# A change to a kernel

A Trainium2 kernel in raw Bass. Each change is traced through the code before it is run; then its result is given, and at the end why.

## The reference

~~~python
import jax, jax.numpy as jnp
from jax import lax
import numpy as np
D_MODEL = 1024
BATCH = 1
SEQ = 1024
DEPTH = 2
CHUNK = 64
Q_BLOCK = 2 * CHUNK
N_MIXERS = 2
CONV_WIDTH = 3
MIX_WIDTH = D_MODEL
SB_HEADS = 16
SB_HEAD_DIM = MIX_WIDTH // SB_HEADS
N_MEM = 256
MEM_HEADS = 4
MEM_HEAD_DIM = 128
MEM_WIDTH = MEM_HEADS * MEM_HEAD_DIM
IN_WIDTH = 3 * MIX_WIDTH + MEM_WIDTH
OUT_WIDTH = MIX_WIDTH + MEM_WIDTH
D_FF = -(-(8 * D_MODEL) // (3 * 256)) * 256
N_CONV_LAYERS = (DEPTH + N_MIXERS - 1) // N_MIXERS
EPS = 1e-6
kernel_name = "hybrid_shortconv_stickbreaking_memxattn"
def rmsnorm(x, g):
    xf = x.astype(jnp.float32)
    y = xf * lax.rsqrt(jnp.mean(xf * xf, axis=-1, keepdims=True) + EPS)
    return (y * g.astype(jnp.float32)).astype(x.dtype)
def short_conv_mixer(b_gate, c_gate, u, w_conv):
    y = c_gate * u
    y = lax.conv_general_dilated(
        y, w_conv[:, None, :].astype(y.dtype),
        window_strides=(1,),
        padding=[(CONV_WIDTH - 1, 0)],
        dimension_numbers=("NWC", "WIO", "NWC"),
        feature_group_count=y.shape[-1])
    return b_gate * y
def stick_breaking_attention(q, k, v):
    b, h, s, dh = q.shape
    n_blk = s // Q_BLOCK
    scale = dh ** -0.5
    kf = k.astype(jnp.float32)
    vf = v.astype(jnp.float32)
    q_blocks = q.astype(jnp.float32).reshape(b, h, n_blk, Q_BLOCK, dh).transpose(2, 0, 1, 3, 4)
    key_pos = jnp.arange(s)
    def block(args):
        qb, t0 = args
        t = t0 + jnp.arange(Q_BLOCK)
        mask = key_pos[None, :] < t[:, None]
        z = jnp.einsum("bhqd,bhkd->bhqk", qb, kf) * scale
        log_keep = jnp.where(mask, jax.nn.log_sigmoid(-z), 0.0)
        later = lax.cumsum(log_keep, axis=3, reverse=True) - log_keep
        log_a = jax.nn.log_sigmoid(z) + later
        a = jnp.where(mask, jnp.exp(log_a), 0.0)
        return jnp.einsum("bhqk,bhkd->bhqd", a, vf)
    out = lax.map(block, (q_blocks, jnp.arange(n_blk) * Q_BLOCK))
    return out.transpose(1, 2, 0, 3, 4).reshape(b, h, s, dh).astype(q.dtype)
def memory_cross_attention(q, mem_kv, g_q, g_k):
    b, s, _ = q.shape
    m = mem_kv.shape[1]
    k, v = jnp.split(mem_kv, 2, axis=-1)
    qh = rmsnorm(q.reshape(b, s, MEM_HEADS, MEM_HEAD_DIM), g_q)
    kh = rmsnorm(k.reshape(b, m, MEM_HEADS, MEM_HEAD_DIM), g_k)
    vh = v.reshape(b, m, MEM_HEADS, MEM_HEAD_DIM)
    scores = jnp.einsum("bshd,bmhd->bhsm", qh, kh).astype(jnp.float32) * (MEM_HEAD_DIM ** -0.5)
    p = jax.nn.softmax(scores, axis=-1).astype(vh.dtype)
    o = jnp.einsum("bhsm,bmhd->bshd", p, vh)
    return o.reshape(b, s, MEM_WIDTH)
def setup_inputs(seed: int = 0) -> dict:
    key = jax.random.key(seed)
    ks = jax.random.split(key, 13)
    f32 = jnp.float32
    x = jax.random.normal(ks[0], (BATCH, SEQ, D_MODEL), f32)
    mem = jax.random.normal(ks[1], (BATCH, N_MEM, D_MODEL), f32)
    w_in = jax.random.normal(ks[2], (DEPTH, D_MODEL, IN_WIDTH), f32) * D_MODEL ** -0.5
    w_out = jax.random.normal(ks[3], (DEPTH, OUT_WIDTH, D_MODEL), f32) * OUT_WIDTH ** -0.5
    w_mem_kv = jax.random.normal(ks[4], (DEPTH, D_MODEL, 2 * MEM_WIDTH), f32) * D_MODEL ** -0.5
    w_conv = jax.random.normal(ks[5], (N_CONV_LAYERS, CONV_WIDTH, MIX_WIDTH), f32) * CONV_WIDTH ** -0.5
    w_ffn_in = jax.random.normal(ks[6], (DEPTH, D_MODEL, 2 * D_FF), f32) * D_MODEL ** -0.5
    w_ffn_out = jax.random.normal(ks[7], (DEPTH, D_FF, D_MODEL), f32) * D_FF ** -0.5
    g_mix = 1.0 + 0.02 * jax.random.normal(ks[8], (DEPTH, D_MODEL), f32)
    g_mem = 1.0 + 0.02 * jax.random.normal(ks[9], (DEPTH, D_MODEL), f32)
    g_ffn = 1.0 + 0.02 * jax.random.normal(ks[10], (DEPTH, D_MODEL), f32)
    g_q = 1.0 + 0.02 * jax.random.normal(ks[11], (DEPTH, MEM_HEAD_DIM), f32)
    g_k = 1.0 + 0.02 * jax.random.normal(ks[12], (DEPTH, MEM_HEAD_DIM), f32)
    return {"x": x, "mem": mem, "w_in": w_in, "w_out": w_out, "w_mem_kv": w_mem_kv,
            "w_conv": w_conv, "w_ffn_in": w_ffn_in, "w_ffn_out": w_ffn_out,
            "g_mix": g_mix, "g_mem": g_mem, "g_ffn": g_ffn, "g_q": g_q, "g_k": g_k}
def reference(x, mem, w_in, w_out, w_mem_kv, w_conv, w_ffn_in, w_ffn_out,
              g_mix, g_mem, g_ffn, g_q, g_k):
    b, s, _ = x.shape
    for i in range(DEPTH):
        h = rmsnorm(x, g_mix[i])
        proj = h @ w_in[i]
        p0, p1, p2 = jnp.split(proj[..., :3 * MIX_WIDTH], 3, axis=-1)
        q_mem = proj[..., 3 * MIX_WIDTH:]
        if i % N_MIXERS == 0:
            mixed = short_conv_mixer(p0, p1, p2, w_conv[i // N_MIXERS])
        else:
            def heads(t):
                return t.reshape(b, s, SB_HEADS, SB_HEAD_DIM).transpose(0, 2, 1, 3)
            o = stick_breaking_attention(heads(p0), heads(p1), heads(p2))
            mixed = o.transpose(0, 2, 1, 3).reshape(b, s, MIX_WIDTH)
        mem_kv = rmsnorm(mem, g_mem[i]) @ w_mem_kv[i]
        mem_out = memory_cross_attention(q_mem, mem_kv, g_q[i], g_k[i])
        x = x + jnp.concatenate([mixed, mem_out], axis=-1) @ w_out[i]
        h = rmsnorm(x, g_ffn[i])
        gate, up = jnp.split(h @ w_ffn_in[i], 2, axis=-1)
        x = x + (jax.nn.silu(gate) * up) @ w_ffn_out[i]
    return x
_drawn_inputs = setup_inputs
def setup_inputs(seed=0):
    import zlib
    import numpy as np
    out = dict(_drawn_inputs(seed))
    spreads = {}
    factors = {'g_mem': 8.0, 'g_ffn': 3.366, 'g_q': 8.0, 'g_k': 8.0}
    for name, (base, spread) in spreads.items():
        noise = np.random.default_rng([zlib.crc32(name.encode()), seed]).standard_normal(out[name].shape)
        drawn = base * np.exp(spread * noise) if base else spread * noise
        out[name] = __import__('jax').numpy.asarray(drawn.astype(out[name].dtype))
    for name, factor in factors.items():
        out[name] = (out[name] * factor).astype(out[name].dtype)
    return out
~~~

## The kernel

This version passes the check below. Parts that the changes do not touch are left out, as marked.

~~~python
from contextlib import ExitStack
import numpy as np
import concourse.bass as bass
from concourse import mybir
F32 = mybir.dt.float32
F32R = mybir.dt.float32r
ALU = mybir.AluOpType
ACT = mybir.ActivationFunctionType
AX_X = mybir.AxisListType.X
P = 128
SEQ, DM, LAYERS = 1024, 1024, 2
KB = DM // P
HALF = 512
NMEM, MHEADS = 256, 4
SHEAD = 64
# ... lines 16 to 25 left out
ADDS = PRODUCTS * DOWN_PAIRS
# ... lines 27 to 33 stand in the diff
C_LEAD = 4
# ... lines 35 to 76 left out
        at = (DM + b * P, 2 * DM + b * P) if kind == "cu" else (b * P, (b + 1) * P)
# ... lines 78 to 80 left out
def trunk(nc, xT, memT, wpack, vectors, out):
    base = {}
# ... lines 83 to 102 left out
    with ExitStack() as ctx:
# ... lines 104 to 107 left out
        def place(name, shape, dt, offset=None):
            size = 4 * int(np.prod(shape[1:]))
            if offset is None:
                offset = cursor[0]
                cursor[0] += (size + 31) // 32 * 32
            assert offset + size <= arena_bytes, (name, offset, size, arena_bytes)
            return nc.alloc_sbuf_tensor_at(name, shape, dt, offset=arena_start + offset)
        def sem(name):
            return ctx.enter_context(nc.semaphore(name))
# ... lines 117 to 120 left out
        for s in range(WSLOTS):
            slot_at.append(cursor[0])
            raw.append(place(f"raw{s}", [P, UCOLS], F32))
# ... lines 124 to 132 stand in the diff
        taps = place("taps", [P, 3, KB], F32)
        g_heads = place("g_heads", [P, 2, LAYERS], F32)
        g_qk = place("g_qk", [P, LAYERS], F32)
# ... lines 136 to 147 left out
        recip = place("recip", [P, KB], F32)
        eps_r2 = place("eps_r2", [P, KB], F32)
        Z = cursor[0]
# ... lines 151 to 163 stand in the diff
        va_lo = place("va_lo", [P, 2, MHEADS * P], F32R, Z + 52 * K1)
# ... lines 165 to 171 stand in the diff
        k_lo = place("k_lo", [P, MHEADS * NMEM], F32R, Z + 20 * K1)
# ... lines 173 to 177 left out
        ME = Z + 48 * K1 + 32
# ... lines 179 to 197 left out
        c_sum = [x[:, lows[kh], highs[h]] for kh, h in c_at]
        third, first, second = (slot_at[(base["E", 0][0] + j) % WSLOTS] for j in (-1, 0, 1))
        cquads = [place(f"cquads{p}", [P, 4, HALF], F32, at) for p, at in enumerate((ME, third + 4 * K1))]
# ... lines 201 to 217 stand in the diff
                [place(f"me_hi1{h}", [P, SEQ], F32R, Z + at * K1) for h, at in enumerate((8, 12, 20, 24))]
        me_lo = [place(f"me_lo0{h}", [P, SEQ], F32R, Z + (16 + 4 * h) * K1 + 32) for h in range(MHEADS)], \
                [place("me_lo10", [P, SEQ], F32R, Z + 40 * K1)] + \
                [place(f"me_lo1{h}", [P, SEQ], F32R, ME + 4 * h * K1) for h in range(1, MHEADS)]
        piece_at = [place(f"piece{j}", [P, HALF], F32, Z + at * K1) for j, at in
                    enumerate((4, 6, 16, 18, 28, 30, 32, 34, 36, 38))] + \
                   [place(f"piece{10 + j}", [P, HALF], F32, ME + (16 + 2 * j) * K1) for j in range(2)]
# ... lines 225 to 246 left out
        ps = ctx.enter_context(nc.psum_tensor("ps", [P, 8, HALF], F32))
        def banks(b, n=2):
            return ps[:, b:b + n, :].rearrange("p a c -> p (a c)")
# ... lines 250 to 259 left out
        consts_made = sem("consts_made")
        ident_steps = sem("ident_steps")
# ... lines 262 to 270 left out
        acc_added = sem("acc_added")
# ... lines 272 to 278 stand in the diff
        msq_ready = sem("msq_ready")
# ... lines 280 to 284 left out
        mg_lo_ready = sem("mg_lo_ready")
# ... lines 286 to 292 stand in the diff
        ka_lo_ready = sem("ka_lo_ready")
# ... lines 294 to 299 left out
        rqv_ready = sem("rqv_ready")
        rqs_ready = sem("rqs_ready")
        rq_step = sem("rq_step")
        rq_ready = sem("rq_ready")
# ... lines 304 to 316 left out
        csum_step = sem("csum_step")
# ... lines 318 to 325 left out
        x_spilled = sem("x_spilled")
# ... lines 327 to 329 left out
        z_full = sem("z_full")
        keep_ready = sem("keep_ready")
        sig_ready = sem("sig_ready")
        scanned = sem("scanned")
        a_ready = sem("a_ready")
# ... lines 335 to 340 left out
        so_stored = [sem(f"so_stored{p}") for p in range(2)]
# ... lines 342 to 347 stand in the diff
        mx_loaded = sem("mx_loaded")
# ... lines 349 to 388 left out
        SECONDS = [blk for k0, k1, kn in PARTS for blk in range(k1, k1 + kn)]
# ... lines 390 to 399 left out
        def slot(k, h):
# ... lines 401 to 454 left out
        def key_count(r, t):
            return 2 * P * t + (r + 1) * P
# ... lines 457 to 459 left out
        ITEMS, ROWS, CHUNKS = 8, 16, CHUNKS_BEFORE[8]
# ... lines 461 to 468 left out
        for it, counts in enumerate(FILL_LAST):
# ... lines 470 to 477 left out
        for it, counts in enumerate(FILL):
# ... lines 479 to 501 left out
        def _(sp):
            for name, src in vectors:
                dst = {"gain": gain, "taps": taps, "g_heads": g_heads}[name]
# ... lines 505 to 546 left out
            def ffn(i):
                u0, f0, v0 = base["F", i]
                nu = 2 * i + 1
                def load_pair(n, p):
                    dst = quads[i][p][:].rearrange("q a c -> q (a c)")
# ... lines 552 to 562 left out
                def store_sums(c):
# ... lines 564 to 566 left out
                    done = 4 * (len(SECONDS) * i + seconds_before(c))
# ... lines 568 to 679 left out
            for m in range(KB - 2):
                sp.wait_ge(x_added, x_final(LAYERS - 1, m - m % 2, 1))
                sp.dma_start(out[:, m, :], x[:, m, :]).then_inc(out_stored, 16)
            for m, h in ((KB - 2, 0), (KB - 1, 1), (KB - 1, 0), (KB - 2, 1)):
                sp.wait_ge(x_added, x_final(LAYERS - 1, m, h))
                sp.dma_start(out[:, m, ln[h]], x[:, m, ln[h]]).then_inc(out_stored, 16)
# ... lines 686 to 701 stand in the diff
            def add_squares(nu, m):
                for h in range(2):
                    n = 2 * KB * nu + 2 * m + h
                    pool.wait_ge(sq_ready, n + 1)
                    if m > 0:
                        pool.wait_ge(acc_added, n - 1)
                        pool.tensor_tensor(R[:, ln[h]], R[:, ln[h]], squares[nu][:, h, :], ALU.add
                                           ).then_inc(acc_added, 1)
                    else:
                        if nu % 2 == 1:
                            pool.wait_ge(evacuated, base["E", nu // 2][2])
                        pool.tensor_copy(R[:, ln[h]], squares[nu][:, h, :]).then_inc(acc_added, 1)
# ... lines 714 to 723 left out
            for i in range(LAYERS):
# ... lines 725 to 733 left out
                if i % 2 == 0:
                    def part(n, dst, a, b, op):
                        if n > 0:
                            pool.wait_ge(csum_step, n)
# ... lines 738 to 748 stand in the diff
                    def conv_first(p):
# ... lines 750 to 752 left out
                        pool.tensor_tensor(csum[:], cquads[p % 2][:, 1:3, :], cquads[p % 2][:, 0:2, :], ALU.subtract
# ... lines 754 to 781 left out
                if i % 2 == 1:
                    pool.wait_ge(xg_lo_ready, 2 * KB * (2 * i + 1))
                    pool.wait_ge(acc_added, 2 * KB * (2 * i + 1))
                    pool.dma_start(d_x, x[:]).then_inc(x_spilled, 16)
# ... lines 786 to 797 stand in the diff
# ... lines 798 to 803 left out
                            if not last:
# ... lines 805 to 807 left out
                                pool.dma_start(d_mix[bass.ds(hp, 1), rows, toks].rearrange("a p c -> (a p) c"),
                                               o_sum[rows, it % 2, :]).then_inc(so_stored[it % 2], 16)
# ... lines 810 to 855 left out
        def _(act):
# ... lines 857 to 882 left out
            def norm_root(nu):
                act.wait_ge(stat_full, nu + 1)
# ... lines 885 to 894 stand in the diff
                if m % 4 == 0:
                    act.wait_ge(mem_in[m // 4], 16)
                act.activation(mg_hi[0][:, m, :], mem[:, m, :], ACT.Copy, scale=gain[:, 1, 0, m:m + 1]
# ... lines 898 to 942 left out
            for i in range(LAYERS):
# ... lines 944 to 967 left out
                def query_root(h):
                    act.wait_ge(rqv_ready, MHEADS * i + h + 1)
                    act.activation(rq_s[:], rq_v[:], ACT.Sqrt).then_inc(rqs_ready, 1)
# ... lines 971 to 980 left out
                if i == 0:
                    act.wait_ge(xg_lo_ready, 2 * KB)
                    for m in range(KB):
                        act.activation(x[:, m, :], x[:, m, :], ACT.Copy, scale=gain[:, 0, 0, m:m + 1]
                                       ).then_inc(x_scaled, 1)
                    act.wait_ge(kv_stored, 64 * LAYERS)
                for h in range(2):
                    for half in range(2):
# ... lines 989 to 1005 stand in the diff
# ... lines 1006 to 1008 left out
                    act.activation(pT_hi[:, b].rearrange("p a c -> p (a c)"), ps[:, 6 + b, :], ACT.Copy
                                   ).then_inc(pT_hi_ready, 1)
                    for done in ([n - 1] if n > 0 else []) + ([n] if n == BATCHES - 1 else []):
                        act.wait_ge(mo_full, BATCHES * i + done + 1)
                        act.activation(me_f[:, done // 4, done % 4 * 2 * P:(done % 4 + 1) * 2 * P], ps[:, 2, 0:2 * P],
                                       ACT.Copy).then_inc(mo_ready, 1)
                u0, f0, v0 = base["C", i]
                if i % 2 == 0:
# ... lines 1017 to 1047 left out
                    def conv_pair(p):
# ... lines 1049 to 1061 left out
                        act.activation(m1[:, ln[0]], ps[:, xb, :], ACT.Copy).then_inc(c_copied, 1)
# ... lines 1063 to 1073 left out
                        act.activation(m0[:, ln[1]], ps[:, xb, :], ACT.Copy).then_inc(c_copied, 1)
# ... lines 1075 to 1081 stand in the diff
                        granule(q, 0)
# ... lines 1083 to 1087 left out
                else:
                    def sigmoids(row, par, r, t):
# ... lines 1090 to 1097 stand in the diff
                            half = ln[piece % 2]
                            for other in range(1 + piece // 2):
                                for hh in range(2):
                                    slot, rows, twin = head_place(hh, to)
                                    dst = (sq, sk)[piece // 2]
                                    act.activation(dst[twin if other else rows, slot, half], tf[rows, half], ACT.Copy
                                                   ).then_inc(sqk_hi_ready, 1)
                        if piece >= 6:
                            act.wait_ge(vT_full, hp * 2 + (piece - 5))
                            dst = sv[:, to, 4 * (piece - 6):4 * (piece - 5), :, 0:SHEAD]
# ... lines 1108 to 1167 left out
                        mixed_hi(m, h)
# ... lines 1169 to 1176 stand in the diff
                act.wait_ge(me_loaded, 16 * (i + 2))
                for m in range(MHEADS):
                    act.activation(me_hi[i % 2][m][:], me_f[:, m, :], ACT.Copy).then_inc(me_hi_ready, 1)
# ... lines 1180 to 1328 left out
        def _(dve):
            def prep(u, more=0, rounds=0):
# ... lines 1331 to 1334 left out
                dve.tensor_tensor(w_lo[s][:], raw[s][:], fp(w_hi[s][:]), ALU.subtract
                                  ).then_inc(w_lo_ready, 1)
            def split(nu, m, h):
                i, g = nu // 2, 2 * (nu % 2)
                dve.wait_ge(xg_hi_ready, split_count(nu, m, h))
                dve.scalar_tensor_tensor(xg_lo[:, m, ln[h]], x[:, m, ln[h]], gain[:, g, i, m:m + 1],
# ... lines 1341 to 1356 stand in the diff
            dve.wait_ge(consts_in, 48)
            def memory_lo(i):
                for m in range(KB):
                    dve.wait_ge(mg_hi_ready, KB * i + m + 1)
                    dve.scalar_tensor_tensor(mg_lo[i][:, m, :], mem[:, m, :], gain[:, 1, i, m:m + 1],
                                             fp(mg_hi[i][:, m, :]), ALU.mult, ALU.subtract).then_inc(mg_lo_ready, 1)
# ... lines 1363 to 1369 stand in the diff
            dve.reciprocal(mr[:], mrt[:]).then_inc(mr_ready, 1)
# ... lines 1371 to 1374 left out
            def normed_keys(i):
                dve.wait_ge(kspread, i + 1)
# ... lines 1377 to 1384 left out
            for i in range(LAYERS):
# ... lines 1386 to 1402 left out
                for g in range(2):
# ... lines 1404 to 1408 left out
                    for mb in range(2):
                        dve.wait_ge(va_hi_ready, MHEADS * i + 2 * g + mb + 1)
                        cols = slice(g * 2 * P, (g + 1) * 2 * P)
                        dve.scalar_tensor_tensor(
# ... lines 1413 to 1419 stand in the diff
                    normed_keys(LAYERS - 1)
                prep(u0 + 2)
                prep(u0 + 3)
                def query_half(h, half):
                    hd = MHEADS * i + h
                    dve.wait_ge(qsq_ready, 2 * hd + half + 1)
                    dve.tensor_tensor(q_lo[:, h % 2, ln[half]], ps[:, (6 if h == 1 else 0) + half, :],
                                      fp(q_hi[:, h % 2, ln[half]]), ALU.subtract).then_inc(evacuated, 1)
                def query_root(h):
                    hd = MHEADS * i + h
                    dve.wait_ge(qstat_full, hd + 1)
                    if hd > 0:
                        dve.wait_ge(rq_ready, hd)
                    dve.tensor_tensor(rq_v[:], ps[:, 3, 0:KB], eps_r2[:], ALU.add).then_inc(rqv_ready, 1)
                    dve.wait_ge(rqs_ready, hd + 1)
                    y, s0 = rq[:, h % 2, :], 4 * hd
                    dve.reciprocal(y, rq_s[:]).then_inc(rq_step, 1)
                    dve.wait_ge(rq_step, s0 + 1)
                    dve.tensor_tensor(rq_t[:], rq_v[:], y, ALU.mult).then_inc(rq_step, 1)
                    dve.wait_ge(rq_step, s0 + 2)
                    dve.tensor_tensor(rq_t[:], rq_t[:], y, ALU.mult).then_inc(rq_step, 1)
                    dve.wait_ge(rq_step, s0 + 3)
                    dve.tensor_scalar(rq_t[:], rq_t[:], -0.5, 1.5, ALU.mult, ALU.add).then_inc(rq_step, 1)
                    dve.wait_ge(rq_step, s0 + 4)
                    dve.tensor_tensor(y, y, rq_t[:], ALU.mult).then_inc(rq_ready, 1)
                    dve.wait_ge(rq_ready, hd + 1)
# ... lines 1446 to 1458 left out
                def normalize(n):
# ... lines 1460 to 1465 left out
                    dve.tensor_tensor(prob[:, b], prob[:, b], rsums[:, b, :].unsqueeze(2).to_broadcast([P, 2, NMEM]),
                                      ALU.mult).then_inc(prob_ready, 1)
# ... lines 1468 to 1471 left out
                dve.tensor_scalar(eps_r2[:], ps[:, 5, 0:KB], EPS, EPS, ALU.add, ALU.mult).then_inc(eps_ready, 1)
# ... lines 1473 to 1479 stand in the diff
                normalize(0)
                for n in range(BATCHES):
                    b, g = n % 2, BATCHES * i + n
                    if n in (2, 4, 6, 8):
# ... lines 1484 to 1490 stand in the diff
# ... lines 1491 to 1493 left out
                    dve.tensor_tensor(pT_lo[:, b].rearrange("p a c -> p (a c)"), ps[:, 6 + b, :],
                                      fp(pT_hi[:, b].rearrange("p a c -> p (a c)")), ALU.subtract
# ... lines 1496 to 1505 left out
                if i % 2 == 0:
# ... lines 1507 to 1562 left out
                    def conv_pair(p):
                        xb, yb, zb = conv_banks(p)
                        m0, m1 = conv_dst(p)
                        def add(q, dst, b, source):
# ... lines 1567 to 1610 left out
# ... lines 1611 to 1621 stand in the diff
                            dve.wait_ge(bank_full, hp * 3 + (f0 + part + 1))
                        else:
                            dve.wait_ge(w_used, hp * 3 + (u0 + part + 1))
                        if part > 0:
                            dve.wait_ge(sqk_lo_ready, hp * 8 + (4 * part - 2 + 2 * h))
                        if part == 2:
                            dve.wait_ge(sqk_hi_ready, hp * 12 + (8 + 4 * h))
                        if part == 0:
                            dve.scalar_tensor_tensor(tf[:, ln[h]], ps[:, b, :], float(SHEAD) ** -0.5,
                                                     R[:, ln[h]], ALU.mult, ALU.mult).then_inc(evacuated, 1)
                        else:
                            scaled(tf[:, ln[h]], b, h)
                    def lo_part(hp, to, piece):
                        part, half = piece // 2, ln[piece % 2]
                        for hh in range(2):
                            slot, rows, twin = head_place(hh, to)
# ... lines 1638 to 1653 left out
                    def pair(hp, par, last, first=False):
                        for it in range(ITEMS):
# ... lines 1656 to 1672 left out
                            if not (last and it == ITEMS - 1):
                                for r in range(2):
                                    row = hp * ROWS + (2 * (it + 1) + r)
# ... lines 1676 to 1699 left out
                            if last:
                                dst = mx[rows, KB - 1, t * 2 * P:(t + 1) * 2 * P]
                            else:
                                dst = o_sum[rows, it % 2, :]
# ... lines 1704 to 1710 left out
                    for piece in range(6):
# ... lines 1712 to 1714 left out
                        if piece == 2:
                            dve.memset(fp(sk_lo[0][SHEAD:P, :]), 0.0).then_inc(zeros_made, 1)
                            dve.memset(fp(sk_lo[1][0:SHEAD, :]), 0.0).then_inc(zeros_made, 1)
                        if piece < 4:
# ... lines 1719 to 1729 stand in the diff
# ... lines 1730 to 1811 left out
                def fill(dst, n, b0):
# ... lines 1813 to 1911 left out
                def pair(c):
# ... lines 1913 to 1915 left out
                    def add(q, dst, b, source):
# ... lines 1917 to 1986 left out
        def _(pe):
# ... lines 1988 to 2005 left out
            def norm(nu):
                pe.wait_ge(acc_added, 2 * KB * (nu + 1))
# ... lines 2008 to 2017 stand in the diff
                s = u % WSLOTS
                pe.wait_ge(w_lo_ready, u + 1)
                for k in range(KB):
# ... lines 2021 to 2023 left out
                    last = three(ps[:, n, 0:NMEM], w_hi[s][:, c], w_lo[s][:, c], mg_hi[i][:, k, :], mg_lo[i][:, k, :],
# ... lines 2025 to 2031 stand in the diff
# ... lines 2032 to 2036 left out
            for i in range(LAYERS):
# ... lines 2038 to 2040 left out
                for n in range(MHEADS):
# ... lines 2042 to 2049 stand in the diff
                    if i > 0 and g == 1:
# ... lines 2051 to 2069 left out
            for i in range(LAYERS):
                u0, f0, v0 = base["B", i]
                def qstat(h):
                    hd = MHEADS * i + h
                    pe.wait_ge(qsq_ready, 2 * hd + 2)
                    if hd > 0:
                        pe.wait_ge(rqv_ready, hd)
                    for b in range(KB):
                        last = pe.matmul(ps[:, 3, b:b + 1], qsq[:, h % 2, b * P:(b + 1) * P], mean_head[:, 0:1],
                                         start=True, stop=True)
                    last.then_inc(qstat_full, 1)
                def scores(n):
                    h, b, g = n // 4, n % 2, BATCHES * i + n
# ... lines 2083 to 2089 stand in the diff
                    for j in range(2):
# ... lines 2091 to 2131 left out
                    pe.wait_ge(x_added, ADDS * i - 2 * PRODUCTS)
# ... lines 2133 to 2140 stand in the diff
                else:
                    pe.wait_ge(x_added, ADDS * i)
                unit(u0 + 1, 0, lambda h: 6 + h, (None, None))
# ... lines 2144 to 2157 stand in the diff
                    turn_probs(n)
# ... lines 2159 to 2212 left out
                else:
                    def z(row, par, hh, r, t, first):
                        if not first:
                            pe.wait_ge(sig_ready, row - 1)
                        slot = head_place(hh, par)[0]
                        q = slice((2 * t + r) * P, (2 * t + r + 1) * P)
                        n = key_count(r, t)
# ... lines 2220 to 2229 stand in the diff
                        if 0 in ks:
                            if h == 0:
                                pe.wait_ge(w_lo_ready, hp * 3 + (u0 + part + 1))
                            if not first:
                                free = hp * ROWS + (ROWS // 2 * (piece // 3) - ROWS)
                                if piece % 3 == 0:
                                    if piece == 0:
                                        pe.wait_ge(evacuated, hp * 6 + v0)
                                    if piece == 3 or not start:
                                        pe.wait_ge(sig_ready, free)
# ... lines 2240 to 2259 left out
                    def turn(hp, it, c, par, first):
                        n = CHUNKS_BEFORE[it] + c
                        if c == 0:
                            pe.wait_ge(a_ready, hp * ROWS + (2 * it + 2))
                        if not (first and n < 2):
                            pe.wait_ge(aT_lo_ready, hp * CHUNKS + (n - 1))
                        at = ((0, 0), (0, 1), (1, 1)) if c == it % 4 else ((0, 0), (0, 1), (1, 0), (1, 1))
# ... lines 2267 to 2273 stand in the diff
                        pe.wait_ge(aT_lo_ready, hp * CHUNKS + (n + 1))
                        if c == 0 and not (first and it == 0):
                            pe.wait_ge(o_sum_ready, hp * ITEMS + it)
                        for kk in range(2):
                            v = sv[:, par, 2 * c + kk, it // 4, :]
# ... lines 2279 to 2307 left out
                    def pair(hp, par, last, first=False):
                        steps = [0]
                        def fill(n):
# ... lines 2311 to 2319 left out
                        for it in range(ITEMS):
# ... lines 2321 to 2343 left out
                            for c in range(t + 1):
# ... lines 2345 to 2348 left out
                                weighted(hp, it, c, par, first)
                                if c + 2 <= t:
                                    turn(hp, it, c + 2, par, first)
                    for piece in range(2, 6):
                        if piece == 5:
# ... lines 2354 to 2359 stand in the diff
                    for n in range(2):
# ... lines 2361 to 2413 left out
                unit(u0, 0, lambda h: h, (v0 - 3, v0 - 2), first=nu, halves=(0,))
# ... lines 2415 to 2422 stand in the diff
                pe.wait_ge(r_ready, nu + 1)
# ... lines 2424 to 2519 left out
~~~

## The check

Each version is built for the chip and then run in the instruction-level simulator with its race detector on. The run must end, and the outputs must be finite and agree with the reference within bounds. A version can fail by a data race, a semaphore race, a deadlock, NaN or inf, wrong values, a read of memory that it has not written, or a refusal by the build. The simulator fills memory that was never written with NaN and refuses most reads of bytes that still belong to an earlier tile. The race detector takes semaphore waits and drains, with what follows from them, as order. Queue order serves between TensorE's matmuls and transposes, except in the row-tile case below; on another engine it does not order a compute instruction's write after an earlier compute instruction's read, whatever the distance. It also counts as data races, when nothing orders them, two engines on one PSUM bank and 32-partition quadrant, reads included; two matmuls from different row tiles of one tiling mode into one bank and quadrant; and two Pool instructions in which different Q7 cores both read or both write the same 16 partitions, the cores being counted from each operand's start partition. A wait on an engine's compute instruction covers its earlier compute instructions. Most reads of SBUF or PSUM bytes last written under another tensor's name are refused, padding included.

## Change 1, to the kernel above

~~~diff
--- before.py
+++ after.py
@@ -27,7 +27,6 @@
 EPS = 1e-6
 UCOLS = KB * P
 WSLOTS = 3
-MASKED = -1.0e30
 A_UNITS = 2 * MHEADS
 B_UNITS = MHEADS
 C_UNITS = 3 * KB
@@ -124,9 +123,8 @@
             w_hi.append(place(f"w_hi{s}", [P, UCOLS], F32R))
             w_lo.append(place(f"w_lo{s}", [P, UCOLS], F32R))
         R = place("R", [P, SEQ], F32)
-        ident = place("ident", [P, P], F32)
-        ident_r = place("ident_r", [P, P], F32R)
-        mask_r = place("mask_r", [P, P], F32R)
+        fence_1 = place("fence_1", [P, 2 * P], F32)
+        ident = fence_1[:, P:2 * P]
         mean_all = place("mean_all", [P, P], F32)
         mean_head = place("mean_head", [P, P], F32)
         gain = place("gain", [P, 3, LAYERS, KB], F32)
@@ -151,13 +149,11 @@
         K1 = 1024
         squares = [place(f"squares{i}", [P, 2, HALF], F32, Z + at * K1) for i, at in enumerate((36, 48, 60))]
         squares.append(squares[1])
-        diag = place("diag", [P, KB, P], F32, Z + 60 * K1)
         mem = place("mem", [P, KB, NMEM], F32, Z)
         mg_hi = [place("mg_hi0", [P, KB, NMEM], F32R, Z + 8 * K1), place("mg_hi1", [P, KB, NMEM], F32R, Z + 56 * K1)]
         mg_lo = [place("mg_lo0", [P, KB, NMEM], F32R, Z + 16 * K1), place("mg_lo1", [P, KB, NMEM], F32R, Z)]
         kf = place("kf", [P, MHEADS * NMEM], F32, Z + 24 * K1)
         ksq = place("ksq", [P, MHEADS * NMEM], F32, Z + 28 * K1)
-        kdiag = place("kdiag", [P, KB, P], F32, Z + 32 * K1)
         ka_hi = place("ka_hi", [P, MHEADS * NMEM], F32R, Z + 40 * K1)
         ka_lo = place("ka_lo", [P, MHEADS * NMEM], F32R, Z + 44 * K1)
         va_hi = place("va_hi", [P, 2, MHEADS * P], F32R, Z + 48 * K1)
@@ -165,7 +161,6 @@
         msq = place("msq", [P, KB, NMEM], F32, Z + 56 * K1)
         mr = place("mr", [P, NMEM], F32, Z + 64 * K1)
         mrt = place("mrt", [P, NMEM], F32, Z + 65 * K1)
-        mask_f = place("mask_f", [P, P], F32, Z + 66 * K1)
         q_hi = place("q_hi", [P, 2, SEQ], F32R, Z)
         q_lo = place("q_lo", [P, 2, SEQ], F32R, Z + 8 * K1)
         k_hi = place("k_hi", [P, MHEADS * NMEM], F32R, Z + 16 * K1)
@@ -201,17 +196,20 @@
         ring = [first + 4 * K1 * j for j in range(3)] + [second + 4 * K1 * j for j in range(3)] + [third]
         cg_hi = [place(f"cg_hi{q}", [P, HALF], F32R, at) for q, at in enumerate(ring)]
         cg_lo = [place(f"cg_lo{q}", [P, HALF], F32R, at + 2 * K1) for q, at in enumerate(ring)]
-        keep = place("keep", [P, 2, 2, SEQ], F32, 0)
-        sig = place("sig", [P, 2, 2, SEQ], F32, 16 * K1)
+        ROW = (SEQ - P, SEQ)
+        row_at = [[4 * sum(ROW) * par + 4 * ROW[0] * r for r in range(2)] for par in range(2)]
+        keep = [[place(f"keep{par}{r}", [P, ROW[r]], F32, row_at[par][r]) for r in range(2)] for par in range(2)]
+        sig = [[place(f"sig{par}{r}", [P, ROW[r]], F32, 15 * K1 + row_at[par][r]) for r in range(2)] for par in range(2)]
+        o_sum = place("o_sum", [P, 2, 2 * P], F32, 30 * K1)
         sq = place("sq", [P, 3, SEQ], F32R, Z)
         sk = place("sk", [P, 3, SEQ], F32R, Z + 12 * K1)
         sk_lo = [place("sk_lo0", [P, SEQ], F32R, Z + 24 * K1), place("sk_lo1", [P, SEQ], F32R, Z + 28 * K1),
-                 place("sk_lo2", [P, SEQ], F32R, ME + 11 * K1)]
+                 place("sk_lo2", [P, SEQ], F32R, ME + 8 * K1)]
         sv = place("sv", [P, 2, KB, 2, P], F32R, Z + 32 * K1)
         aT_hi = place("aT_hi", [P, 2, 2, 2 * P], F32R, ME)
         aT_lo = place("aT_lo", [P, 2, 2, 2 * P], F32R, ME + 4 * K1)
-        o_sum = place("o_sum", [P, 2, 2 * P], F32, ME + 8 * K1)
-        o_low = place("o_low", [P, 2 * P], F32, ME + 10 * K1)
+        fence = place("fence", [P, SEQ], F32, ME + 12 * K1)
+        o_low = place("o_low", [P, 2 * P], F32, ME + 20 * K1)
         tf = place("tf", [P, SEQ], F32, ME + 16 * K1)
         mx = place("mx", [P, KB, SEQ], F32, 64 * K1)
         me_hi = [place(f"me_hi0{h}", [P, SEQ], F32R, Z + 4 * h * K1) for h in range(MHEADS)], \
@@ -272,7 +270,6 @@
         stat_full = sem("stat_full")
         root_ready = sem("root_ready")
         recip_ready = sem("recip_ready")
-        diag_ready = sem("diag_ready")
         spread = sem("spread")
         r_ready = sem("r_ready")
         eps_ready = sem("eps_ready")
@@ -286,7 +283,6 @@
         ksq_ready = sem("ksq_ready")
         kstat_full = sem("kstat_full")
         kroot_ready = sem("kroot_ready")
-        kdiag_ready = sem("kdiag_ready")
         kspread = sem("kspread")
         kn_ready = sem("kn_ready")
         ka_hi_ready = sem("ka_hi_ready")
@@ -342,6 +338,8 @@
         sqk_hi_ready = sem("sqk_hi_ready")
         sqk_lo_ready = sem("sqk_lo_ready")
         zeros_made = sem("zeros_made")
+        fence_made = sem("fence_made")
+        edges_made = sem("edges_made")
         vT_full = sem("vT_full")
         vT_hi_ready = sem("vT_hi_ready")
         vT_lo_ready = sem("vT_lo_ready")
@@ -686,16 +684,12 @@
             sp.wait_ge(out_stored, 16 * (KB + 2))
         @block.gpsimd
         def _(pool):
-            pool.memset(ident[:], 0.0).then_inc(ident_steps, 1)
-            pool.memset(mask_f[:], MASKED).then_inc(ident_steps, 1)
+            pool.memset(fence_1[:], 0.0).then_inc(ident_steps, 1)
             pool.memset(mean_all[:], 1.0 / DM).then_inc(consts_made, 1)
             pool.memset(mean_head[:], 1.0 / P).then_inc(consts_made, 1)
-            pool.wait_ge(ident_steps, 2)
+            pool.wait_ge(ident_steps, 1)
             pool.affine_select(out=ident[:], in_=ident[:], compare_op=ALU.not_equal, fill=1.0, base=0,
-                               pattern=[[-1, P]], channel_multiplier=1).then_inc(ident_steps, 1)
-            pool.affine_select(out=mask_f[:], in_=mask_f[:], compare_op=ALU.is_ge,
-                               fill=0.0, base=0, pattern=[[1, P]], channel_multiplier=-1
-                               ).then_inc(ident_steps, 1)
+                               pattern=[[-1, P]], channel_multiplier=1).then_inc(consts_made, 1)
             pool.wait_ge(w_hi_ready, 3)
             for h in range(2):
                 pool.dma_start(x[:, :, ln[h]], xT[:, :, ln[h]]).then_inc(x_in, 16)
@@ -738,11 +732,13 @@
                         pool.tensor_tensor(dst, a, b, op).then_inc(csum_step, 1)
                     pool.wait_ge(x_scaled, KB)
                     pool.wait_ge(acc_added, 2 * KB)
-                    a11, a21, a12, a22 = c_sum[0], c_sum[1], c_sum[3], c_sum[6]
-                    part(0, a11, a11, a21, ALU.subtract)
-                    part(1, a21, a21, a22, ALU.add)
-                    part(2, a22, a22, a11, ALU.subtract)
-                    part(3, a12, a12, a22, ALU.subtract)
+                    pool.wait_ge(rq_ready, 1)
+                    for k in range(4):
+                        a11, a21, a12, a22 = (c_sum[q][:, k, :] for q in (0, 1, 3, 6))
+                        part(4 * k, a11, a11, a21, ALU.subtract)
+                        part(4 * k + 1, a21, a21, a22, ALU.add)
+                        part(4 * k + 2, a22, a22, a11, ALU.subtract)
+                        part(4 * k + 3, a12, a12, a22, ALU.subtract)
                     for h in range(MHEADS):
                         pool.wait_ge(mo_ready, BATCHES * i + 4 * h + 4)
                         pool.dma_start(d_me[:, h, :], me_f[:, h, :]).then_inc(me_stored, 16)
@@ -786,12 +782,16 @@
                     for h in range(MHEADS):
                         pool.wait_ge(mo_ready, BATCHES * i + 4 * h + 4)
                         pool.dma_start(d_me[:, h, :], me_f[:, h, :]).then_inc(me_stored, 16)
+                    pool.wait_ge(x_spilled, 16)
+                    for par in range(2):
+                        for r in range(2):
+                            pool.memset(sig[par][r][:, ROW[r] - 1:ROW[r]], 0.0).then_inc(edges_made, 1)
                     def weigh(row, par, r, t):
                         n = key_count(r, t)
                         pool.wait_ge(scanned, row + 1)
                         pool.wait_ge(sig_ready, row + 1)
-                        pool.tensor_tensor(sig[:, par, r, 0:n - 1], sig[:, par, r, 0:n - 1],
-                                           keep[:, par, r, 1:n], ALU.mult).then_inc(a_ready, 1)
+                        a = sig[par][r][:, ROW[r] - n:ROW[r] - 1]
+                        pool.tensor_tensor(a, a, keep[par][r][:, 1:n], ALU.mult).then_inc(a_ready, 1)
                     def pair(hp, last):
                         for it in range(ITEMS):
                             if last and it == 0:
@@ -885,10 +885,7 @@
                 act.activation(root[:], ps[:, 5, 0:KB], ACT.Sqrt, bias=eps[:, 0:1]).then_inc(root_ready, 1)
             def norm_spread(nu):
                 act.wait_ge(spread, nu + 1)
-                act.activation(R[:], banks(4), ACT.Copy, scale=float(P)).then_inc(r_ready, 1)
-            act.wait_ge(ident_steps, 4)
-            act.activation(ident_r[:], ident[:], ACT.Copy).then_inc(consts_made, 1)
-            act.activation(mask_r[:], mask_f[:], ACT.Copy).then_inc(consts_made, 1)
+                act.activation(R[:], banks(4 if nu % 2 else 2), ACT.Copy).then_inc(r_ready, 1)
             prep(0)
             act.wait_ge(consts_in, 48)
             for m in range(KB):
@@ -989,17 +986,16 @@
                         query_half(h, half)
                 norm_root(2 * i)
                 query_root(0)
-                query_root(1)
-                norm_spread(2 * i)
                 prep(u0 + 4)
                 exps(0)
+                norm_spread(2 * i)
                 for n in range(BATCHES):
                     b, g = n % 2, BATCHES * i + n
                     if n in (2, 4, 6, 8):
                         query_half(2 + (n - 2) // 4, (n // 2 + 1) % 2)
                     if n == 5:
                         prep(u0 + 5)
-                    if n in (6, 10):
+                    if n in (2, 6, 10):
                         query_root(n // 4 + 1)
                     if n + 1 < BATCHES:
                         exps(n + 1)
@@ -1075,7 +1071,7 @@
                         then(p, 6)
                     prep(u0 + 2)
                     prep(u0 + 3)
-                    act.wait_ge(csum_step, 4)
+                    act.wait_ge(csum_step, 16)
                     for q in (1, 2, 4):
                         sum_hi(q)
                     for q in range(6):
@@ -1090,8 +1086,8 @@
                         n = key_count(r, t)
                         act.wait_ge(z_full, row + 1)
                         z = banks(2 * r)[:, 0:n]
-                        act.activation(keep[:, par, r, 0:n], z, ACT.Sigmoid, scale=-1.0).then_inc(keep_ready, 1)
-                        act.activation(sig[:, par, r, 0:n], z, ACT.Sigmoid).then_inc(sig_ready, 1)
+                        act.activation(keep[par][r][:, 0:n], z, ACT.Sigmoid, scale=-1.0).then_inc(keep_ready, 1)
+                        act.activation(sig[par][r][:, ROW[r] - n:ROW[r] - 1], z[:, 0:n - 1], ACT.Sigmoid).then_inc(sig_ready, 1)
                     def project(hp, to, piece, b=7):
                         if piece < 4:
                             act.wait_ge(evacuated, hp * 6 + (v0 + piece + 1))
@@ -1169,8 +1165,8 @@
                 else:
                     act.wait_ge(o_sum_ready, ITEMS * KB)
                     act.dma_start(me_f[:], d_me).then_inc(me_loaded, 16)
+                    act.wait_ge(mx_loaded, 16)
                     act.dma_start(x[:], d_x).then_inc(x_back, 16)
-                    act.wait_ge(mx_loaded, 16)
                     for m, h in mix_order:
                         act.activation(xg_hi[:, m, ln[h]], mx[:, m, ln[h]], ACT.Copy).then_inc(mx_hi_ready, 1)
                 prep(u0 + (5 if i % 2 else 2))
@@ -1341,16 +1337,9 @@
                                          fp(xg_hi[:, m, ln[h]]), ALU.mult, ALU.subtract).then_inc(xg_lo_ready, 1)
             def reciprocals(ready, done):
                 dve.wait_ge(ready[0], ready[1])
-                if done > 1:
-                    dve.wait_ge(recip_ready, done - 1)
                 dve.reciprocal(recip[:], root[:]).then_inc(recip_ready, 1)
-                dve.wait_ge(recip_ready, done)
-            def diagonal(dst, signal):
-                dve.tensor_tensor(dst[:], ident[:].unsqueeze(1).to_broadcast([P, KB, P]),
-                                  recip[:].unsqueeze(2).to_broadcast([P, KB, P]), ALU.mult).then_inc(signal, 1)
             def norm(nu):
                 reciprocals((root_ready, nu + 1), LAYERS + nu + 1)
-                diagonal(diag, diag_ready)
             def scaled(dst, b, h):
                 dve.tensor_tensor(dst, ps[:, b, :], R[:, ln[h]], ALU.mult).then_inc(evacuated, 1)
             dve.memset(eps[:], EPS).then_inc(eps_ready, 1)
@@ -1363,7 +1352,7 @@
             prep(0)
             memory_lo(0)
             prep(1)
-            dve.scalar_tensor_tensor(g_qk[:], g_heads[:, 0, :], float(P) ** 0.5, g_heads[:, 1, :],
+            dve.scalar_tensor_tensor(g_qk[:], g_heads[:, 0, :], float(P) ** -0.5, g_heads[:, 1, :],
                                      ALU.mult, ALU.mult).then_inc(gqk_ready, 1)
             prep(2)
             dve.wait_ge(mroot_ready, 2)
@@ -1413,7 +1402,6 @@
                             va_lo[:, mb, cols], ps[:, value_bank(i, g) + mb, 0:2 * P], mcol[:, mb:mb + 1],
                             fp(va_hi[:, mb, cols]), ALU.mult, ALU.subtract).then_inc(evacuated, 1)
                 reciprocals((kroot_ready, i + 1), i + 1)
-                diagonal(kdiag, kdiag_ready)
             for i in range(LAYERS):
                 u0, f0, v0 = base["B", i]
                 if i == 0:
@@ -1473,7 +1461,6 @@
                 dve.wait_ge(eps_ready, i + 2)
                 norm(2 * i)
                 query_root(0)
-                query_root(1)
                 prep(u0 + 4)
                 maxima(0)
                 maxima(1)
@@ -1484,7 +1471,7 @@
                         query_half(2 + (n - 2) // 4, (n // 2 + 1) % 2)
                     if n == 5:
                         prep(u0 + 5)
-                    if n in (6, 10):
+                    if n in (2, 6, 10):
                         query_root(n // 4 + 1)
                     if n + 2 < BATCHES:
                         maxima(n + 2)
@@ -1611,11 +1598,12 @@
                     for p in range(CONV_PAIRS):
                         conv_pair(p)
                 else:
-                    def scan(row, par, r, t):
-                        n = key_count(r, t)
+                    def scan(row, par, r, t, ones=fence):
+                        n, width = key_count(r, t), ones.shape[1]
                         dve.wait_ge(keep_ready, row + 1)
-                        k = keep[:, par, r, 0:n][:, ::-1]
-                        dve.tensor_tensor_scan(k, k, k, 1.0, ALU.mult, ALU.bypass).then_inc(scanned, 1)
+                        k = keep[par][r][:, 0:n][:, ::-1]
+                        dve.tensor_tensor_scan(k, k, ones[:, width - n:width][:, ::-1], 0.0, ALU.mult, ALU.add
+                                               ).then_inc(scanned, 1)
                     def project(hp, piece, b=7):
                         part, h = piece // 2, piece % 2
                         if h == 0:
@@ -1719,11 +1707,14 @@
                             lo_part(0, 0, piece)
                         if piece == 4:
                             for r in range(2):
-                                scan(r, 0, r, 0)
+                                scan(r, 0, r, 0, fence_1)
                     for n in range(2):
                         values(0, 0, n, 6 + n)
                     dve.wait_ge(me_stored, 16 * MHEADS * (i + 1))
                     dve.memset(fp(sk_lo[2][0:SHEAD, :]), 0.0).then_inc(zeros_made, 1)
+                    dve.memset(fence[:, 0:SEQ - P], 0.0).then_inc(fence_made, 1)
+                    dve.tensor_copy(fence[:, SEQ - P:SEQ], ident[:]).then_inc(fence_made, 1)
+                    dve.wait_ge(fence_made, 2)
                     pair(0, 0, False, first=True)
                     with dve.Fori(0, KB // 2 - 1) as d:
                         pair(d * 2 + 1, 1, False)
@@ -2008,10 +1999,10 @@
                 for b in range(KB):
                     last = pe.matmul(ps[:, 5, b:b + 1], R[:, b * P:(b + 1) * P], mean_all[:, 0:1], start=True, stop=True)
                 last.then_inc(stat_full, 1)
-            def spread_factors(src, b, signal):
-                for h in range(2):
-                    last = pe.matmul(ps[:, b + h, :], mean_head[:], src[:, 4 * h:4 * h + 4, :].rearrange("p a c -> p (a c)"),
-                                     start=True, stop=True)
+            def spread_factors(b, signal):
+                for j in range(KB):
+                    last = pe.matmul(ps[:, b + j // 4, j % 4 * P:(j % 4 + 1) * P], recip[:, j:j + 1].to_broadcast([P, P]),
+                                     ident[:], start=True, stop=True)
                 last.then_inc(signal, 1)
             def memory_keys(i, n):
                 u = base["A", i][0] + n
@@ -2025,7 +2016,7 @@
                                  k == 0, k == KB - 1)
                 last.then_inc(w_used, 1)
             memory_keys(0, 0)
-            pe.wait_ge(consts_made, 4)
+            pe.wait_ge(consts_made, 3)
             pe.wait_ge(msq_ready, 1)
             for k in range(KB):
                 pe.matmul(ps[:, 4, 0:NMEM], mean_all[:], msq[:, k, :], start=(k == 0), stop=(k == KB - 1))
@@ -2042,8 +2033,8 @@
                     if i > 0 or n > 0:
                         memory_keys(i, n)
                 if i > 0:
-                    pe.wait_ge(kdiag_ready, i)
-                    spread_factors(kdiag, 6, kspread)
+                    pe.wait_ge(recip_ready, i)
+                    spread_factors(6, kspread)
                 if i == 0:
                     pe.wait_ge(mroot_ready, 2)
                 for g in range(2):
@@ -2083,7 +2074,6 @@
                     pe.wait_ge(evacuated, v0 + 2 * h + 2)
                     if n == 0:
                         pe.wait_ge(kv_loaded, 64 * (i + 1))
-                        pe.wait_ge(r_ready, 2 * i + 1)
                     if n >= 2:
                         pe.wait_ge(exp_done, 2 * (g - 1))
                     ks = slice(h * NMEM, (h + 1) * NMEM)
@@ -2133,8 +2123,8 @@
                 unit(u0, 0, lambda h: h, (None, None), first=2 * i, halves=(0,))
                 if i == 0:
                     pe.wait_ge(evacuated, v0)
-                    pe.wait_ge(kdiag_ready, LAYERS)
-                    spread_factors(kdiag, 6, kspread)
+                    pe.wait_ge(recip_ready, LAYERS)
+                    spread_factors(6, kspread)
                 unit(u0, 0, lambda h: h, (None, None), first=2 * i, halves=(1,))
                 if i == 0:
                     pe.wait_ge(kn_ready, LAYERS)
@@ -2144,14 +2134,16 @@
                 norm(2 * i)
                 qstat(0)
                 quarter_unit(2, 0)
-                pe.wait_ge(diag_ready, 2 * i + 1)
-                spread_factors(diag, 4, spread)
-                qstat(1)
                 scores(0)
+                pe.wait_ge(recip_ready, LAYERS + 2 * i + 1)
                 scores(1)
+                pe.wait_ge(rqv_ready, MHEADS * i + 1)
+                spread_factors(2, spread)
                 quarter_unit(2, 1)
                 for n in range(BATCHES):
-                    if n in (5, 9):
+                    if n == 1:
+                        pe.wait_ge(r_ready, 2 * i + 1)
+                    if n in (1, 5, 9):
                         qstat(1 + n // 4)
                     if n + 2 < BATCHES:
                         scores(n + 2)
@@ -2220,10 +2212,9 @@
                         for c in range(0, n, HALF):
                             w = min(HALF, n - c)
                             o = ps[:, 2 * r + c // HALF, :]
-                            final = c + w == n
                             pe.matmul(o[:, 0:w], sq[:, slot, q], sk[:, slot, c:c + w], start=True, stop=False)
-                            pe.matmul(o[:, 0:w], sq[:, slot, q], sk_lo[slot][:, c:c + w], start=False, stop=not final)
-                        pe.matmul(o[:, w - P:w], ident_r[:], mask_r[:], start=False, stop=True).then_inc(z_full, 1)
+                            scored = pe.matmul(o[:, 0:w], sq[:, slot, q], sk_lo[slot][:, c:c + w], start=False, stop=True)
+                        scored.then_inc(z_full, 1)
                     def project(hp, piece, ks=range(KB), first=False, start=False):
                         part, h = piece // 2, piece % 2
                         s = (u0 + part) % WSLOTS
@@ -2267,7 +2258,7 @@
                         for j, (kk, r) in enumerate(at):
                             k = 2 * c + kk
                             last = pe.transpose(ps[:, 4 + n % 2, j * P:(j + 1) * P],
-                                                sig[:, it % 2, r, k * P:(k + 1) * P], ident[:])
+                                                sig[it % 2][r][:, ROW[r] - key_count(r, it % 4) + k * P:][:, 0:P], ident[:])
                         last.then_inc(aT_full, 1)
                     def weighted(hp, it, c, par, first):
                         n, t = CHUNKS_BEFORE[it] + c, it % 4
@@ -2354,6 +2345,7 @@
                             pe.wait_ge(sqk_lo_ready, 8)
                             pe.wait_ge(sqk_hi_ready, 12)
                             pe.wait_ge(zeros_made, 2)
+                            pe.wait_ge(edges_made, 4)
                             for r in range(2):
                                 z(r, 0, 0, r, 0, True)
                         project(0, piece, first=True)
@@ -2415,8 +2407,8 @@
                 unit(u0, 0, lambda h: h, (v0 - 3, v0 - 2), first=nu, halves=(1,), ks=range(2))
                 norm(nu)
                 unit(u0, 0, lambda h: h, (v0 - 3, v0 - 2), first=nu, halves=(1,), ks=range(2, 5))
-                pe.wait_ge(diag_ready, nu + 1)
-                spread_factors(diag, 4, spread)
+                pe.wait_ge(recip_ready, LAYERS + nu + 1)
+                spread_factors(4, spread)
                 unit(u0, 0, lambda h: h, (v0 - 3, v0 - 2), first=nu, halves=(1,), ks=range(5, KB))
                 unit(u0 + 1, 0, lambda h: 2 + h, (v0 - 1, v0))
                 unit(u0 + 2, 0, lambda h: 6 + h, (None, None))
~~~

### Trace

1. The hunks, in order.
- `MASKED`, `ident_r`, `mask_r`, `mask_f`, `diag`, `kdiag` go. `fence_1` [P, 256] arrives and `ident` becomes its columns 128..255.
- `keep`/`sig` become four tensors each, with row widths 896 and 1024. `o_sum` moves to arena byte 30 K. `sk_lo2`, `o_low` and a new `fence` are placed at ME+8 K, ME+20 K and ME+12 K.
- Semaphores `diag_ready` and `kdiag_ready` go; `fence_made` and `edges_made` come.
- Pool: one memset and one select build the identity; the csum parts become 16; four edge memsets into `sig`; `weigh` is reindexed.
- Act: `norm_spread` reads banks 4 or 2 without scale; `query_root(1)` moves to n=2; the sigmoids are reindexed; the `mx_loaded` wait moves before the x reload.
- DVE: `reciprocals` loses two waits; `g_qk` scale flips exponent; the scan gets a fence operand; the fence is made.
- PE: `spread_factors` uses a broadcast `recip` column against `ident`; the mask matmul goes; the transposes read `sig` at an offset; waits change.

2. Constants. `pool.memset(fence_1[:], 0.0)` increments `ident_steps` to 1, and the select waits 1. The select fills 1.0 where p-j equals 0, giving the identity. `consts_made` counts two memsets plus the select, 3, and PE waits 3. Formerly two memsets plus two act copies made 4. The new count agrees. Two Pool memsets precede the select, on other tensors.

3. Spread arithmetic. The stationary is `recip[:, j:j+1].to_broadcast([P, P])`, with element (k, m) = recip[k, j]; the moving is `ident`. The output at (m, n) is the sum over k of recip[k, j]·ident[k, n] = recip[n, j], which is token j·128+n in every row. The old form averaged with 1/P and act multiplied by P, so dropping `scale=float(P)` agrees. For keys, the factor was 1/128 of `recip` before, folded as P**0.5 in `g_qk`; now P**-0.5. Ratio 128: consistent. All matmuls use `start=True, stop=True` and nothing accumulates, so repeated bit clearing inside a bank does no harm. A step of 0 along the free dimension is a plain element step.

4. Does `recip` get overwritten too early? The waits `recip_ready, done - 1` and `recip_ready, done` go from `reciprocals`. Sequence: key roots 1 and 2, then norms 3, 4 and on. For write 2 (keys of layer 1), PE must have read recip 1 in `spread_factors(6, kspread)`, which sits in the second iteration of the PE loop. The reciprocal waits `kroot_ready`, i+1 = 2. The act root for i=1 needs kstat for i=1; its PE order relative to that spread is in lines left out. However, at i=1 the values loop has `if i > 0 and g == 1:` followed by lines left out. DVE calls `normed_keys`, waiting `kspread`, also partly unseen. kstat(1) follows the keys' squares of layer 1, which come from `memory_keys(1, n)`; the spread stands after that loop and the statistic most plausibly later, but the printed lines do not show it. For write 3, norm(0) waits `root_ready` 1, which follows `stat_full` 1 from PE's `norm(0)`. That stands after `spread_factors(6, kspread)` in PE's order; matmuls complete in program order, so `stat_full` covers it. The DVE `normed_keys` wait also precedes. Norm 1 on: stat_full nu+1 comes after the previous spread in PE order. Closed for these.

5. Spread in banks 2–3 for even nu. `qstat` writes bank 3 columns 0..7, and DVE reads these in `rqv_ready`. PE waits `rqv_ready, MHEADS * i + 1` before `spread_factors(2, spread)`: for i=0 that is 1, which covers that read. Bank 2 holds `mo` output, `ps[:, 2, 0:2 * P]`, from later batches. Act reads banks 2 and 3 in `norm_spread`, and PE waits `r_ready, 2 * i + 1` at n==1, before `qstat(1)`. The batch n=0 runs `scores(2)` and `turn_probs(0)`, with the `mo` product of batch 0 possibly in n=0.

6. Is batch 0's output written into bank 2 before n==1? Act reads `mo` for `done = n - 1` at trip n, so the weighted product of batch n-1 is issued around PE trip n. The lines after `turn_probs(n)` are left out; act reading `mo_full` n at trip n+1, the last one specially, shows PE lagging one batch as well or issuing immediately with act lagging. With a weighted step needing `pT_lo` of the same n, a lag is natural. The `r_ready` wait placed at n==1 before `qstat(1)` fits a first bank-2 write in trip 1. Unseen otherwise; no fault is shown.

7. Scores banks: `scores(0)` and `scores(1)` precede the spread, as does `quarter_unit(2, 0)`. Previously `scores(0)` waited `r_ready`; now not. Scores use `q_hi`, `k_hi`, and `prob`; R is not read by them. Score banks would be 4 and 5, the ones formerly taken by the spread at `banks(4)`. Bank 5 holds stat columns that act's root reads and `eps_r2` reads from `ps[:, 5, 0:KB]`. The wait `recip_ready, LAYERS + 2 * i + 1` = 3 stands before `scores(1)`: recip 3 follows the root and, on DVE, `dve.wait_ge(eps_ready, i + 2)`, set after the DVE read of bank 5. So bank 5 is free. `scores(0)` on bank 4: earlier readers such as act's old R reads in odd nu are long past. Act's R copy for nu odd uses bank 4 as before.

8. Cycle check of the B preamble. PE waits `rqv_ready` 1: DVE's `query_root(0)` adds after `qstat_full` 1 and `eps_r2`. DVE then waits `rqs_ready` 1: act does `norm_root`, `query_root(0)`, `prep`, `exps(0)`, `norm_spread`. `exps(0)` needs DVE maxima(0), from `scores(0)`; PE issues this without waiting for act's `norm_root` or the steps after it. `norm_spread` needs `spread` 1, which needs `rqv_ready` 1. DVE runs prep, maxima(0), maxima(1): needs scores(1). PE's `quarter_unit(2, 1)` needs prep of u0+2, done. At n==1 PE waits r_ready from act, after `exps(0)`. Act does not wait on n=1 products before that. `query_root(1)` at n=2 in both act and DVE follows `qstat(1)` in PE's n=1, which waits `rqv_ready` hd=1. At n==2 act waits `rqv_ready` 2 and DVE waits `rqs_ready` 2: mutual in the right order. The `qsq_ready` counts for head 1 come from earlier halves. No cycle.

9. Does anything need rq of head 1 before n=2? Batch n's head is n//4, so head 1 begins at batch 4, with `exps(4)` run at n=3 and maxima(4) at n=2. Act at n=2 calls `query_root(1)` before `exps(3)`. Fine. `rq[:, h % 2]` rewritten by head 2 at n=6 as before.

10. Act `query_half(2, ...)` at n=2 writes q slot 0 as before. In `qsq[:, h % 2]`, head 2's first half at n=2 overwrites slot 0, read by qstat(0), already complete. For head 3, n=6,8 overwrites slot 1, read by qstat(1), at PE n=1. Fine.

11. csum: 4 parts per k, k 0..3, 16 increments, each after the first waiting `csum_step, n`. Act waits 16. `c_sum` views have four row blocks, so k in 0..3 fits. The same arithmetic holds. The extra `rq_ready` 1 wait is met by DVE without Pool.

12. Layout. Rows: 4·1920 = 7680 bytes per par, two make 15360 = 15 K exactly; sig starts at 15 K and ends at 30 K; `o_sum` takes 2 K, ending at 32 K. That lies inside the region formerly occupied by keep and sig (0..32 K). ROW[0] = 896 equals the longest key_count(0, 3) = 768+128; ROW[1] = 1024 equals 768+256. `fence` ME+12..16 K, `tf` 16..20 K, `o_low` 20..22 K, `sk_lo2` 8..12 K, `aT_lo` 4..8 K: disjoint. The Z span to ME+24 K was already used by pieces.

13. Scan. State update is (k·state) + fence, first element starting from 0. Reversed, fence's first element is `ones[width-1]`: column SEQ-1 of `fence` is ident column 127, nonzero only on partition 127. On partition p the 1 appears at fence column SEQ-128+p, thus key n-128+p, the diagonal. So keys above the diagonal give 0; at key n-128+p the state becomes 1; below it multiplies keep[j]. Thus keep'[j] = product of keep over j..t-1, with keep'[t] = 1. The mask key < t demands a[j] = sig[j]·keep'[j+1]; j = t-1 gives sig·1, and j ≥ t gives sig·0. Right. `fence_1` has width 256: for r=0, n=128 takes columns 128..255, identity; r=1, n=256 takes zeros and identity. Right.

14. Sigmoid and weigh. `sig` is right-aligned: columns ROW-n..ROW-2 hold n-1 values; the last column ROW-1 stays 0 by the edge memset. The product `keep[1:n]` has n-1 values. Transposes read from ROW-n+k·128, 128 columns, the last block ending at ROW-1, thus including the zero edge. `sig[it % 2][r]` matches `par` if it%2 alternates, and key_count(r, it%4) matches t. Good: a zero column for key n-1, which nobody may attend.

15. Edge memsets: Pool waits `x_spilled` 16, which waits for x read out, since these low arena bytes hold x. PE waits `edges_made` 4 before z, so act's sigmoids follow z_full. Pool and weigh touch disjoint columns. The memsets are four tensors, no shared written bytes; two Pool instructions on the same cores are fine. Is x's region otherwise being used? x reads by DVE split for xg_lo precede spill via `xg_lo_ready`; act's xg_hi reads precede those by the split's wait. Closed. The first keep and sig writes by act are now ordered through edges_made.

16. Fence memset at ME+12..16 K: DVE waits `me_stored` for me_f there, then memsets; pieces' tf is separate. Both writes precede `dve.wait_ge(fence_made, 2)`. Earlier scans use `fence_1`. Does `o_low` at ME+20 K collide with other data? It is used within the pair only; me_f spans 16 K at most from ME, qsq or prob may lie later, but these ended by me_stored plausibly; full placement is left out. `tf` was at 16 K already and written earlier.

17. The reload hunk. `x` lies low, over keep and sig and now `o_sum`; `d_mix` stores read `o_sum`. The wait `mx_loaded` now precedes `dma_start(x...)`, and mx loads must follow so_stored, so the o_sum reads are over. This closes the moved-buffer hazard. `mx` at 64 K..96 K is disjoint from x's 32 K.

18. `o_sum` at 30 K is in x's last rows: its first DVE write follows a_ready and edges_made through weighted products, hence x_spilled. Closed.

19. z's stop flags: first matmul `start=True`, last `stop=True`. `scored` carries the increment for the last chunk. For n=896 the second chunk is w=384. Fine. PSUM columns beyond n unread by the sigmoids.

20. Weighing. The riskiest place is `recip` write 2 against PE's spread for layer 0 keys, where statistics of layer 1 are in lines left out; next, bank 2 against the first `mo` product. The printed waits `recip_ready, i` and `r_ready, 2 * i + 1` fit both. Every fresh operand has a writer in order, and the scan algebra reproduces the strict mask. The riskiest new access, the right-aligned `sig` edge column, is closed by `pe.wait_ge(edges_made, 4)`. The forecast is a pass.

Verdict before the run: it passes the check (chance of passing: 77 in 100).

### Result

The version passed the check. It also gave the right result on a Trainium2 chip.

## Why change 1 passed

A near version gave wrong values:

~~~text
output 0 (1, 1024, 1024): relative error 5.163e-02 (under 2e-2 is asked for); farthest at (0, 190, 806): -12.9960355758667 for -9.392955780029297
~~~

From that version to this one:

~~~diff
--- before.py
+++ after.py
@@ -340,4 +340,5 @@
         zeros_made = sem("zeros_made")
         fence_made = sem("fence_made")
+        edges_made = sem("edges_made")
         vT_full = sem("vT_full")
         vT_hi_ready = sem("vT_hi_ready")
@@ -782,10 +783,14 @@
                         pool.wait_ge(mo_ready, BATCHES * i + 4 * h + 4)
                         pool.dma_start(d_me[:, h, :], me_f[:, h, :]).then_inc(me_stored, 16)
+                    pool.wait_ge(x_spilled, 16)
+                    for par in range(2):
+                        for r in range(2):
+                            pool.memset(sig[par][r][:, ROW[r] - 1:ROW[r]], 0.0).then_inc(edges_made, 1)
                     def weigh(row, par, r, t):
                         n = key_count(r, t)
                         pool.wait_ge(scanned, row + 1)
                         pool.wait_ge(sig_ready, row + 1)
-                        pool.tensor_tensor(sig[par][r][:, 0:n - 1], sig[par][r][:, 0:n - 1],
-                                           keep[par][r][:, 1:n], ALU.mult).then_inc(a_ready, 1)
+                        a = sig[par][r][:, ROW[r] - n:ROW[r] - 1]
+                        pool.tensor_tensor(a, a, keep[par][r][:, 1:n], ALU.mult).then_inc(a_ready, 1)
                     def pair(hp, last):
                         for it in range(ITEMS):
@@ -1083,5 +1088,5 @@
                         z = banks(2 * r)[:, 0:n]
                         act.activation(keep[par][r][:, 0:n], z, ACT.Sigmoid, scale=-1.0).then_inc(keep_ready, 1)
-                        act.activation(sig[par][r][:, 0:n], z, ACT.Sigmoid).then_inc(sig_ready, 1)
+                        act.activation(sig[par][r][:, ROW[r] - n:ROW[r] - 1], z[:, 0:n - 1], ACT.Sigmoid).then_inc(sig_ready, 1)
                     def project(hp, to, piece, b=7):
                         if piece < 4:
@@ -2254,5 +2259,5 @@
                             k = 2 * c + kk
                             last = pe.transpose(ps[:, 4 + n % 2, j * P:(j + 1) * P],
-                                                sig[it % 2][r][:, k * P:(k + 1) * P], ident[:])
+                                                sig[it % 2][r][:, ROW[r] - key_count(r, it % 4) + k * P:][:, 0:P], ident[:])
                         last.then_inc(aT_full, 1)
                     def weighted(hp, it, c, par, first):
@@ -2341,4 +2346,5 @@
                             pe.wait_ge(sqk_hi_ready, 12)
                             pe.wait_ge(zeros_made, 2)
+                            pe.wait_ge(edges_made, 4)
                             for r in range(2):
                                 z(r, 0, 0, r, 0, True)
~~~

The change drops the mask matmul and lets the scan do the masking. With `ones` holding the identity in its last 128 columns, the scan leaves 0 beyond the diagonal, 1 at key t and products below it, so `weigh` needs only sig[j] times keep[j+1]. That product covers n-1 columns. Key n-1 has no partner and must be zero for every query.

The easiest place to break is that last column. Rows differ in length through `key_count`, so a left-aligned row ends at a different column each time. Here `sig[par][r][:, ROW[r] - n:ROW[r] - 1]` ends every row at one fixed edge. `pool.memset(sig[par][r][:, ROW[r] - 1:ROW[r]], 0.0)` zeroes it once, and no later printed write to `sig` reaches it; the reload of `x` covers those bytes only after the last item.

The near version wrote `sig[par][r][:, 0:n]` with the raw sigmoid, weighed 0:n-1 and transposed all n columns. Column n-1 kept an unmasked sigmoid, so the last key of each row, at or after every query's own position, got weight. That fits the finite message, relative error 5.163e-02. The differing lines are these, with the waits that order the new memsets. Moving a row to the right leaves the values of its other columns as they were, so the repair that passed bears this column out as the cause. The rule, strict `key_pos < t`, comes from the reference code.

The trace in hindsight. The forecast was right. Steps 13 and 14 decided it: the scan gives 1 at key t and 0 beyond, and the block read by the transpose ends on the zeroed edge column. Recounted: ROW[0] = 896 = 768+128, ROW[1] = 1024 = 768+256, 15360 bytes for each of `keep` and `sig`; all agree.

Step 8's "act does `norm_root`, `query_root(0)`, `prep`, `exps(0)`, `norm_spread`" matches the changed order.

Step 12 has two false numbers. `o_low` is [P, 2 * P] of fp32, 1 K, so it ends at ME+21 K and not 22 K. The last piece, at ME + 18 K with 2 K, ends at ME+20 K, so the pieces did not use the span to ME+24 K, and `o_low` lies just past them; the places are disjoint all the same. Step 7 wrongly lists `prob` among the operands of the scores: `prob` is the softmax result that is made from them. Its point that R is not read does not depend on this.

Steps 4, 6, 7 and 16 rested partly on left-out lines or likelihood: the second `recip` write against the layer-0 key spread, the first output in bank 2, the score banks, and what last held `o_low`'s place. The pass settles these for the simulator's check; the chip run gave the right result and shows no ordering beyond that.

To carry over. When masking moves from an added matrix into a scan and a shifted product, check the one column that the shift leaves without a partner: who zeroes it, and whether rows of different length still put it there.
